# A change to a kernel

A Trainium2 kernel in raw Bass. Each change is traced through the code before it is run; then its result is given, and at the end why.

## The inputs

From the reference program:

~~~python
D_MODEL = 1024
BATCH = 1
SEQ = 1024
DEPTH = 1
DEC_BATCH = 8
DEC_SEQ = 1
PAST_LEN = 512
PAGE_SIZE = 128
HEAD_DIM = 64
DIL_GROUPS = ((128, 1), (512, 4), (2048, 16))
HEADS_PER_GROUP = 4
N_ATTN_HEADS = HEADS_PER_GROUP * len(DIL_GROUPS)
ATTN_W = N_ATTN_HEADS * HEAD_DIM
ATTN_OUT_W = HEADS_PER_GROUP * HEAD_DIM
STRIDE_STEPS = 128
CHUNK = 128
SG_GROUPS = 4
SG_GROUP_W = 128
SG_W = SG_GROUPS * SG_GROUP_W
D_FF = -(-8 * D_MODEL // (3 * 256)) * 256
IN_W = 3 * ATTN_W + 2 * SG_W + 2 * D_MODEL
EPS = 1e-6
SCALE = HEAD_DIM ** -0.5
NEG = -1e30
kernel_name = 'gated_dilated_attn_gmlp_decoder_step'
_drawn_inputs = setup_inputs
def setup_inputs(seed: int = 0) -> dict:
    key = jax.random.key(seed)
    ks = jax.random.split(key, 24)
    f32 = jnp.float32
    def nrm(k, shape, scale):
        return jax.random.normal(k, shape, f32) * scale
    def gain(k, shape):
        return 1.0 + 0.05 * jax.random.normal(k, shape, f32)
    cache_len = [min(w, PAST_LEN) for (w, _) in DIL_GROUPS]
    return {
        'x_prompt': nrm(ks[0], (BATCH, SEQ, D_MODEL), 1.0),
        'x_sample': nrm(ks[1], (DEC_BATCH, DEC_SEQ, D_MODEL), 1.0),
        'cache_win0': nrm(ks[2], (DEPTH, DEC_BATCH, cache_len[0], 2, HEADS_PER_GROUP, HEAD_DIM), 1.0),
        'cache_win1': nrm(ks[3], (DEPTH, DEC_BATCH, cache_len[1], 2, HEADS_PER_GROUP, HEAD_DIM), 1.0),
        'cache_win2': nrm(ks[4], (DEPTH, DEC_BATCH, cache_len[2], 2, HEADS_PER_GROUP, HEAD_DIM), 1.0),
        'g_mix_pre': gain(ks[5], (DEPTH, D_MODEL)),
        'g_mix_post': gain(ks[6], (DEPTH, D_MODEL)),
        'g_ffn_pre': gain(ks[7], (DEPTH, D_MODEL)),
        'g_ffn_post': gain(ks[8], (DEPTH, D_MODEL)),
        'w_in': nrm(ks[9], (DEPTH, D_MODEL, IN_W), D_MODEL ** -0.5),
        'ln_v_g': gain(ks[10], (DEPTH, SG_W)),
        'ln_v_b': nrm(ks[11], (DEPTH, SG_W), 0.02),
        'w_sg': nrm(ks[12], (DEPTH, SG_GROUPS, CHUNK, CHUNK), 0.5 * CHUNK ** -0.5),
        'b_sg': 1.0 + nrm(ks[13], (DEPTH, SG_GROUPS, CHUNK), 0.1),
        'w_proj_attn': nrm(ks[14], (DEPTH, ATTN_OUT_W, D_MODEL), ATTN_OUT_W ** -0.5),
        'w_proj_sg': nrm(ks[15], (DEPTH, SG_W, D_MODEL), SG_W ** -0.5),
        'w_out': nrm(ks[16], (DEPTH, D_MODEL, D_MODEL), D_MODEL ** -0.5),
        'w_gate': nrm(ks[17], (DEPTH, D_MODEL, D_FF), D_MODEL ** -0.5),
        'w_up': nrm(ks[18], (DEPTH, D_MODEL, D_FF), D_MODEL ** -0.5),
        'w_down': nrm(ks[19], (DEPTH, D_FF, D_MODEL), D_FF ** -0.5),
    }
def setup_inputs(seed=0):
    import zlib
    import numpy as np
    out = dict(_drawn_inputs(seed))
    spreads = {}
    factors = {'ln_v_b': 2.759}
    for name, (base, spread) in spreads.items():
        noise = np.random.default_rng([zlib.crc32(name.encode()), seed]).standard_normal(out[name].shape)
        drawn = base * np.exp(spread * noise) if base else spread * noise
        out[name] = __import__('jax').numpy.asarray(drawn.astype(out[name].dtype))
    for name, factor in factors.items():
        out[name] = (out[name] * factor).astype(out[name].dtype)
    return out
~~~

## The kernel

This version passes the check below. Parts that the changes do not touch are left out, as marked.

~~~python
from contextlib import ExitStack
import concourse.bass as bass
from concourse import mybir
ALU = mybir.AluOpType
ACT = mybir.ActivationFunctionType
F32 = mybir.dt.float32
F32R = mybir.dt.float32r
BF16 = mybir.dt.bfloat16
I32 = mybir.dt.int32
P = 128
D = 1024
KD = D // P
SEQ = 1024
NS = 8
NT = SEQ + NS
# ... lines 16 to 40 left out
FG = 4
ROUNDS = KF // FG
RG = (0, 3 * P, 6 * P)
NG = (3 * P, 3 * P, NT - 6 * P)
# ... lines 45 to 59 left out
class Steps:
    def __init__(self, eng, sem):
        self.eng, self.sem, self.n, self.term = eng, sem, 0, 0
    def mark(self, ins):
        ins.then_inc(self.sem, 1)
        self.n += 1
    def link(self, ins):
        ins.then_inc(self.sem, 1)
        self.n += 1
        self.eng.wait_ge(self.sem, self.term + self.n)
# ... lines 70 to 74 left out
def build(nc, A, O):
    ctx = ExitStack()
    sem = lambda name: ctx.enter_context(nc.semaphore(name))
    base = (nc.sbuf_base + 31) // 32 * 32
    RB = KD * NT * 4
    R = [base + RB * i for i in range(5)]
    W = base + 5 * RB
    R4 = base + 4 * RB
    X = R4 + RB
    W = nc.sbuf_usable_end // 32 * 32 - 6 * 4096
    XEND = W
    def at(name, shape, dt, off):
        n = 4 if dt in (F32, F32R, I32) else 2
        for s in shape[1:]:
            n *= s
        assert off + n <= nc.sbuf_usable_end, (name, off, n)
        return nc.alloc_sbuf_tensor_at(name, shape, dt, offset=off), off + (n + 31) // 32 * 32
    with ctx:
        w_raw = [at(f"w_raw{i}", [P, 8 * P], F32, W + 4096 * i)[0] for i in range(2)]
        w_hi = [at(f"w_hi{i}", [P, 8 * P], F32R, W + 4096 * (2 + i))[0] for i in range(2)]
        w_lo = [at(f"w_lo{i}", [P, 8 * P], F32R, W + 4096 * (4 + i))[0] for i in range(2)]
        h_hi, _ = at("h_hi", [P, KD, NT], F32R, R[0])
        h_lo, _ = at("h_lo", [P, KD, NT], F32R, R[1])
        xn, _ = at("xn", [P, 8, D], F32, R[0])
        oa_lo, _o = at("oa_lo", [P, 2, NT], F32R, R[3])
        p67, _o = at("p67", [P, 2, NT], F32, _o)
        f_hi = [at(f"f_hi{g}", [P, KD, NG[g]], F32R, R[1] + 4 * KD * RG[g])[0] for g in range(3)]
        mb, _ = at("mb", [P, KD, NT], F32, R[2])
        m_hi, _ = at("m_hi", [P, KD, NT], F32R, R[2])
        a_hi, _o = at("a_hi", [P, FG, NT], F32R, R[2])
        a_lo, _ = at("a_lo", [P, FG, NT], F32R, _o)
        d_hi = [at(f"d_hi{i}", [P, 8 * P], F32R, R[2] + 2 * NT * 4 + 4096 * i)[0] for i in range(2)]
        d_lo = [at(f"d_lo{i}", [P, 8 * P], F32R, R[2] + (FG + 2) * NT * 4 + 4096 * i)[0] for i in range(2)]
        uv, _ = at("uv", [P, 8, NT], F32, R[3])
        ob_hi, _o = at("ob_hi", [P, 4, NT], F32R, R[3])
        ob_lo, _ = at("ob_lo", [P, 4, NT], F32R, _o)
        m_lo, _ = at("m_lo", [P, KD, NT], F32R, R[4])
        y2, _ = at("y2", [P, KD, NT], F32, R[4])
        g_pre, _o = at("g_pre", [P, D], F32, R[2])
        lnvg, _o = at("lnvg", [P, SGW], F32, _o)
        lnvb, _o = at("lnvb", [P, SGW], F32, _o)
        bsg, _o = at("bsg", [P, 4, P], F32, _o)
        wsg, _o = at("wsg", [P, 4, P], F32, _o)
        wsT, _o = at("wsT", [P, 4, P], F32, _o)
        vc, _o = at("vc", [P, 4, P], F32, _o)
        vt, _o = at("vt", [P, SGW], F32, _o)
        mixt, _o = at("mixt", [P, 4, P], F32, _o)
        w00, _o = at("w00", [NS, 8], F32, _o)
        vw, _o = at("vw", [NS, SGW], F32, _o)
        iot, _o = at("iot", [P, 256], I32, _o)
        iom, _o = at("iom", [P, 256], I32, _o)
        gpack, _o = at("gpack", [KD, P], F32, _o)
        assert _o <= R[3]
        oaT, _o = at("oaT", [P, 2, NT], F32, R[3])
        pr_at = _o
        pr, _o = at("pr", [P, 2, 768], F32, _o)
        prT_at = _o
        prT, _o = at("prT", [P, 2, 6, P], F32, _o)
        ob, _o = at("ob", [P, 2, 8, P], F32, _o)
        gt, _o = at("gt", [P, 2, TG], F32, _o)
        assert _o <= R[4]
        srow, _ = at("srow", [4, SEQ], F32, prT_at)
        wb, _ = at("wb", [P, 2, 8, P], F32, pr_at)
        cv, _o = at("cv", [P, 24, 256], F32, R[3] + 2 * NT * 4)
        assert _o <= R[4]
        qk, _o = at("qk", [P, 6, NT], F32, R4)
        vtok, _o = at("vtok", [P, 24, P], F32, _o)
        kst, _ = at("kst", [P, 13, P], F32, _o)
        vT, _o = at("vT", [P, GROUPS, NT], F32, _o)
        VTO = _o + 256
        ga, _o = at("ga", [P, 6, NT], F32, R4)
        oa_hi, _ = at("oa_hi", [P, 2, NT], F32R, _o)
        qb = [at(f"qb{i}", [P, AW], F32, _o + 4 * AW * i)[0] for i in range(2)]
        kraw, _ = at("kraw", [P, 8, 256], F32, R4 + 4 * NT * 4)
        _o += 4 * AW * 2
        assert _o <= X
        f_lo = [at(f"f_lo{g}", [P, KD, NG[g]], F32R, R[3] + 4 * KD * RG[g])[0] for g in range(3)]
        xin = [at(f"xin{i}", [P, D], F32, R4 + 4096 * i)[0] for i in range(8)]
        xins, _ = at("xins", [P, D], F32, X)
        m_far, _o = at("m_far", [P, 2, 256], BF16, XEND - 3648)
        sqkv, _o = at("sqkv", [P, 2, 9, NS], F32, _o)
        st_at, _o = at("st_at", [P, 2, 8, 4], F32, _o)
        mx, _o = at("mx", [P, 2, 2], F32, _o)
        sn, _o = at("sn", [P, 8, 4], F32, _o)
        wt, _o = at("wt", [P, 4, 8, 2], F32, _o)
        ident, _o = at("ident", [P, P], F32, _o)
        gains, _o = at("gains", [P, KD], F32, _o)
        stat, _o = at("stat", [P, 64], F32, _o)
        assert _o <= XEND and XEND - 3648 >= VTO, (_o, XEND)
        kq, _o = at("kq", [P, 2, 256], F32, X)
        ov, _ = at("ov", [P, 2, 256], F32, X)
        qz, _o = at("qz", [P, 2, 3, NS, 2], F32, _o)
        sst, _o = at("sst", [P, 2, 96], F32, _o)
        ssr, _o = at("ssr", [32, 320], F32, _o)
        spT, _o = at("spT", [P, 6, 32], F32, _o)
        smask, _o = at("smask", [32, 3, NS], F32, _o)
        svt, _o = at("svt", [NS, 3, 2, 256], F32, _o)
        qtok, _o = at("qtok", [NS, GROUPS, 256], F32, _o)
        qb.append(at("qb2", [P, AW], F32, _o)[0])
        assert _o <= XEND - 3648
        xs, _o = at("xs", [P, D], F32, X)
# ... lines 176 to 181 stand in the diff
        t1a, _ = at("t1a", [P, D], F32, last1)
        t1b, _ = at("t1b", [P, D], F32, last1 + 4 * KD * NG[2] - 4096)
        t3a, _ = at("t3a", [P, D], F32, last3)
        t3b, _ = at("t3b", [P, D], F32, last3 + 4096)
        tb = [(tA, tB, t1b), (t3a, t3b, t1a), (tA, tB, t1b)]
        tz = [at(f"tz{i}", [P, D], F32, R[1] + 4096 * i)[0] for i in range(3)]
        two = [nc.alloc_psum_tensor(name, [P, 1024], F32) for name in ("bank", "bankC", "psAB", "psT")]
        half = [[x[:, 512 * i:512 * i + 512] for i in range(2)] for x in two]
        bank, psT = [half[0][0], half[0][1], half[1][0]], half[3]
# ... lines 191 to 194 left out
        psY = [bank, [psA, psB, psC]]
        psZ = [psT, psR]
        psZ = [psZ[t % 2] for t in range(7)] + [bank[0:2], [bank[2], psC]]
        psZ2 = [two[3 - t % 2] for t in range(7)] + two[0:2]
        gbank = bank[0:2]
        psS = [[psA, psB], [psC, bank[2]]]
        q_rows = nc.dram_tensor("q_rows", (NS, AW), F32).ap()
        w_in_s = [sem(f"w_landed{i}") for i in range(2)]
        w_hi_s, w_lo_s = sem("w_hi_done"), sem("w_lo_done")
        full = [sem(f"bank_full{i}") for i in range(3)]
        free = [sem(f"bank_free{i}") for i in range(3)]
        dve_s, act_s, pool_s = sem("dve_step"), sem("act_step"), sem("pool_step")
        x_in = [sem(f"x_landed{i}") for i in range(9)]
        eps_s = sem("eps_written")
        gpre_in, small_in, gains_in = sem("g_pre_landed"), sem("small_landed"), sem("gains_landed")
        ident_s, masks_s, gains_t, gains_s = sem("ident_done"), sem("masks_done"), sem("gains_turned"), sem("gains_done")
        x_sq, x_v, x_sd, x_h, x_t, x_hi, x_lo = [sem("x_" + s) for s in (
            "squared", "var", "sd", "scaled", "turned", "hi", "lo")]
        uv_s = sem("uv_copied")
        tril_s, ws_t, ws_c = sem("w_sg_masked"), sem("w_sg_turned"), sem("w_sg_copied")
        ln_u, ln_v, ln_t, ln_var, ln_sd, ln_n, ln_mix, ln_o, ln_hi, ln_lo, ln_w, ln_wt = [sem("ln_" + s) for s in (
            "gelu_u", "gelu_v", "turned", "var", "sd", "normalised", "mixed", "gated", "hi", "lo", "weighted", "wturned")]
        sgv_out = sem("sg_v_stored")
        kv_t, kv_d = sem("kv_turned"), sem("kv_stored")
        kv_c = [sem("kv_copied_act"), sem("kv_copied_dve")]
        at_s, at_m, at_p, at_t0, at_t1, at_c0, at_c1, at_pv, at_o, at_gu = [sem("at_" + s) for s in (
            "scores", "max", "probs", "turned0", "turned1", "copied0", "copied1", "pv", "out", "gated")]
        mg_t, mg_a, mg_d, mg_p, mg_r, mg_e, mg_w, mg_o, mg_done = [sem("merge_" + s) for s in (
            "near_turned", "copied_act", "copied_dve", "near_in_place", "exponents", "exp", "sum", "sum_turned", "done")]
        q_out = sem("s_query_stored")
        sk_in = [sem(f"k_cache_landed{i}") for i in range(8)]
        sq_in = [sem(f"s_query_landed{i}") for i in range(3)]
        sv_in = sem("v_cache_landed")
        s_ov, s_ot = sem("s_pv_copied"), sem("s_pv_turned")
        s_qz, s_kq, s_sc, s_self, s_sst, s_rows, s_ssr, s_exp, s_pn, s_pt, s_ptc, s_pv, s_oa, s_nt, s_nc, s_out = [
            sem("s_" + s) for s in ("queries", "k_times_q", "scores", "self", "scores_out", "rows", "rows_out",
                                    "exp", "probs", "probs_turned", "probs_out", "pv", "o_out", "new_turned", "new_out",
                                    "new_stored")]
        oa_h, oa_s, m_t, m_h, m_l, ga_s = sem("oa_hi"), sem("oa_lo"), sem("m_sum"), sem("m_hi"), sem("m_lo"), sem("ga_tanh")
        xr_in, row_in = [sem(f"x_again{i}") for i in range(9)], sem("gain_row_landed")
        y_full, y_free = [[sem(f"y1_{name}{h}") for h in range(2)] for name in ("full", "free")]
        wo_unit, y_sq, y_v, y_sd = sem("w_out_unit_used"), sem("y1_squared"), sem("y1_var"), sem("y1_sd")
# ... lines 237 to 242 stand in the diff
        block = ctx.enter_context(nc.Block())
        tgc = [slice(TG * t, TG * t + TG) for t in range(3)]
        tgf = [slice(RG[g], RG[g] + NG[g]) for g in range(3)]
        tok = [slice(P * t, P * t + rows_of(t)) for t in range(9)]
        TILES_OF = (3, 6, 9)
        def chunks(w, r0, kc, c0, width):
            return w[r0:r0 + kc * P, bass.ds(c0, width)].rearrange("(k p) c -> p k c", p=P)
# ... lines 250 to 255 left out
        def _(sp):
            w_in = A["w_in"][0]
            def load_w(u, par, src, kc):
                if not isinstance(u, int) or u >= 2:
                    sp.wait_ge(w_lo_s, u - 1)
                sp.dma_start(w_raw[par][:].rearrange("p (k c) -> p k c", k=kc), src).then_inc(w_in_s[par], 16)
            xp = A["x_prompt"][0].rearrange("(t p) d -> t p d", p=P)
            x_s = A["x_sample"].rearrange("b s d -> (b s) d")
            for t in range(8):
                sp.dma_start(xin[t][:], xp[t]).then_inc(x_in[t], 16)
                if t == 0:
                    sp.dma_start(g_pre[:], A["g_mix_pre"][0:1, :].broadcast_to([P, D])).then_inc(gpre_in, 16)
# ... lines 268 to 288 left out
            def store_kv(pair):
                sp.wait_ge(kv_c[0], 5 * (pair + 1))
                sp.wait_ge(kv_c[1], 5 * (pair + 1))
                for g, name in enumerate(("kv_prompt_g0", "kv_prompt_g1", "kv_prompt_g2")):
                    for kv in range(2):
                        dst = O[name][0, 0, :, kv, 2 * pair:2 * pair + 2, :].rearrange("s h d -> s (h d)")
                        src = vtok if kv else kst
                        if g == 0:
                            sp.dma_start(dst, src[:, 7 if kv else 12, :]).then_inc(kv_d, 16)
                            continue
# ... lines 299 to 336 left out
            sp.dma_start(grow[:], A["g_mix_post"][0:1, :].broadcast_to([P, D])).then_inc(row_in, 16)
# ... lines 338 to 357 left out
            sp.dma_start(grow[:], A["g_ffn_post"][0:1, :].broadcast_to([P, D])).then_inc(row_in, 16)
# ... lines 359 to 380 left out
        def _(pe):
            mm = nc.tensor.matmul
# ... lines 383 to 389 left out
            def job(m, par, b, tg, kc, width, hi, lo, out=None, wait=True, aside=None):
                if wait:
                    pe.wait_ge(free[tg], m + 1)
                for k in range(kc):
                    if aside and k in aside:
                        aside[k]()
                    ws = slice(width * k + P * b, width * k + P * b + P)
# ... lines 397 to 409 left out
            def first_job(n):
# ... lines 411 to 416 left out
                job(j, j, 0, tg, 8, P, h_hi, h_lo, bank[n % 3], wait=False)
# ... lines 418 to 430 left out
            turn(psC[:, 0:KD], gpack[:, :]).then_inc(gains_t, 1)
# ... lines 432 to 652 left out
            def sample_pv():
                pe.wait_ge(s_ptc, 3)
                pe.wait_ge(sv_in, 16 * 24)
                for q, ps in ((0, psB), (1, psC)):
                    for g in range(GROUPS - 1):
                        for c in range(4):
                            mm(ps[32 * c:32 * c + 32, 0:256], spT[:, g, :], cv[:, 3 * (4 * q + c) + g, :],
                               start=(g == 0), stop=False)
                for q, ps in ((0, psB), (1, psC)):
                    for c in range(4):
                        mm(ps[32 * c:32 * c + 32, 0:256], spT[0:32, 2, :], cv[0:32, 3 * (4 * q + c) + 2, :],
                           start=False, stop=True)
                for g in range(GROUPS):
                    ins = mm(psA[0:32, 256:512], spT[0:NS, 3 + g, :], svt[:, g, 1, :], start=(g == 0), stop=(g == 2))
# ... lines 667 to 691 left out
            def f_turn(g, k):
                if k == 0:
                    pe.wait_ge(f_tok, 3 * g + 3)
                if 8 * g + k >= 2:
                    pe.wait_ge(f_l, 8 * g + k - 1)
                for i in range(3):
                    rows = rows_of(3 * g + i)
                    ins = turn(psT[k % 2][:, P * i:P * i + rows], tb[g][i][0:rows, P * k:P * k + P])
                ins.then_inc(f_t, 1)
# ... lines 701 to 706 stand in the diff
                    mm(out, m_lo[:, k, tok[t]], w_hi[par][:, ws], start=False, stop=False)
                    ins = mm(out, m_hi[:, k, tok[t]], w_lo[par][:, ws], start=False, stop=(k == KD - 1))
                return ins
            for g in range(3):
                for n in range(8):
                    h, q = n // 4, n % 4
                    u = U0["wo"] + 8 * g + n
                    pe.wait_ge(w_lo_s, u + 1)
                    if g == 0 and h == 0:
                        pe.wait_ge(m_l, 6 * q + 6)
                    for i in range(3):
                        if q == 0 and g:
                            pe.wait_ge(y_free[h], 3 * g - 2 + i)
# ... lines 720 to 728 left out
            def f_job(out, par, tg, aside={}):
                for k in range(KD):
                    if k in aside:
                        f_turn(2, aside[k])
                    ws = slice(P * k, P * k + P)
                    for w, x in ((w_hi, f_hi), (w_hi, f_lo), (w_lo, f_hi)):
                        ins = mm(out[:, 0:NG[tg]], w[par][:, ws], x[tg][:, k, :], start=(k == 0 and w is w_hi and x is f_hi),
                                 stop=(k == KD - 1 and w is w_lo))
                ins.then_inc(full[tg], 1)
            def d_job(out, hi, lo, tg, kc, at):
                for k in range(kc):
                    ws = at(k)
                    mm(out[:, 0:NG[tg]], hi[:, ws], a_hi[:, k, tgf[tg]], start=(k == 0), stop=False)
                    mm(out[:, 0:NG[tg]], hi[:, ws], a_lo[:, k, tgf[tg]], start=False, stop=False)
                    ins = mm(out[:, 0:NG[tg]], lo[:, ws], a_hi[:, k, tgf[tg]], start=False, stop=(k == kc - 1))
# ... lines 744 to 748 left out
            for s in range(2 * len(HEAD)):
# ... lines 750 to 753 left out
                if s < 3:
                    pe.wait_ge(y_free[0], 7 + s)
                else:
                    wait_head(s - 3)
                f_job(bank[s % 3], u % 2, tg, ASIDE.get(s, {}))
            def gate_up(i, js):
                for j in js:
                    for e in range(2):
                        pe.wait_ge(w_lo_s, UF + 12 * i + 2 * j + e + 1)
                        for tg in range(3):
# ... lines 764 to 766 left out
                            f_job(bank[tg], e, tg)
# ... lines 768 to 791 left out
            for n, (kind, tg, b) in enumerate(TAIL):
# ... lines 793 to 813 left out
                else:
                    par = "gu".index(kind)
                    pe.wait_ge(w_lo_s, U0["tail"] + 3 + par)
# ... lines 817 to 822 left out
        def _(act):
            fn = nc.scalar.activation
            def split(u, par, m_used):
                act.wait_ge(w_in_s[par], 16 * (u // 2 + 1) if isinstance(u, int) else u)
                if m_used is not None:
                    act.wait_ge(full[2], m_used)
                fn(w_hi[par][:], w_raw[par][:], ACT.Copy).then_inc(w_hi_s, 1)
            def split_in(u0, per, i, j, m_used):
                u = u0 + j + 2
                par = u % 2
# ... lines 833 to 837 left out
                act.wait_ge(w_in_s[par], 16 * (u // 2 + 1) + 8 * per * i)
                act.wait_ge(full[2], m_used)
                fn(w_hi[par][:], w_raw[par][:], ACT.Copy).then_inc(w_hi_s, 1)
            def square(t):
# ... lines 842 to 845 left out
                fn(uv[0:rows, 2 + t % 6, 0:D], src[0:rows, :], ACT.Square, accum_out=stat[0:rows, t:t + 1]).then_inc(x_sq, 1)
            def x_high(t):
                n = P if t < 8 else NS
                act.wait_ge(x_t, t + 1)
                for a in range(2):
                    fn(h_hi[:, 4 * a:4 * a + 4, P * t:P * t + n], by4(psX[t % 2][a][:, :], n), ACT.Copy).then_inc(x_hi, 1)
            def first_copies(tg, js=(0, 1)):
                for j in js:
                    act.wait_ge(full[tg], j + 1)
                    fn(uv[:, j, tgc[tg]], bank[(2 * tg + j) % 3][:, 0:TG], ACT.Copy).then_inc(free[tg], 1)
            def rms(t):
                rows = P if t < 8 else NS
                act.wait_ge(x_v, t + 1)
                fn(stat[0:rows, 18 + t:19 + t], stat[0:rows, 9 + t:10 + t], ACT.Sqrt).then_inc(x_sd, 1)
# ... lines 860 to 898 left out
            fn(gains[:], psC[:, 0:KD], ACT.Copy).then_inc(gains_s, 1)
            act.wait_ge(ws_t, 1)
            fn(wsT[:, :, :].rearrange("p g t -> p (g t)"), psT[0][:, :], ACT.Copy).then_inc(ws_c, 1)
            with act.Fori(1, 4) as i:
                for j in range(2):
                    for tg in range(3):
                        act.wait_ge(full[tg], 2 * i + j + 1)
                        fn(uv[:, 2 * i + j, tgc[tg]], bank[tg][:, 0:TG], ACT.Copy).then_inc(free[tg], 1)
# ... lines 907 to 924 left out
            def kv_copy(pair):
                for a in range(0, 10, 2):
                    act.wait_ge(kv_t, 10 * pair + a + 1)
                    out = vtok[:, 4 * a:4 * a + 4] if a < 6 else kst[:, 4 * (a - 6):4 * (a - 6) + 4]
                    fn(out, by4(psK[a % 4][:, :]), ACT.Copy).then_inc(kv_c[0], 1)
# ... lines 930 to 939 left out
            for j in range(9):
# ... lines 941 to 944 left out
                fn(stat[0:rows, 40:41], stat[0:rows, 39:40], ACT.Sqrt).then_inc(ln_sd, 1)
# ... lines 946 to 950 left out
                fn(ob_hi[:, :, P * j:P * j + n], mixt[:, :, 0:n], ACT.Copy).then_inc(ln_hi, 1)
# ... lines 952 to 954 left out
            with act.Fori(0, 2) as i:
                for j in range(2):
                    for b in range(2):
                        for tg in range(3):
                            m = 4 * i + 2 * j + b
                            act.wait_ge(full[tg], M0["pb"] + m + 1)
                            fn(mb[:, m, tgc[tg]], bank[tg][:, 0:TG], ACT.Copy, scale=0.5).then_inc(free[tg], 1)
                    split_in(U0["pb"], 2, i, j, M0["pb"] + 4 * i + 2 * j + 2)
            def attention(pair, U, M):
                def probs(T, e):
# ... lines 965 to 967 left out
                    for kind, cols in enumerate((slice(256 - n0, 256), slice(256, 256 + 2 * w))):
                        ins = fn(pr[:, e, cols], pr[:, e, cols], ACT.Exp, scale=SCALE, bias=st_at[:, kind, T, e:e + 1],
                                 accum_out=st_at[:, kind, T, 2 + e:3 + e])
                    ins.then_inc(at_p, 1)
                def copy0(T, e):
# ... lines 973 to 977 left out
                    fn(prT[:, e, 0:half, :], by4(psT[0][:, :])[:, 0:half], ACT.Copy).then_inc(at_c0, 1)
                def copy1(T, e):
# ... lines 980 to 982 left out
                    fn(prT[:, e, half:nb, :], by4(psT[1][:, :])[:, 0:nb - half], ACT.Copy).then_inc(at_c1, 1)
# ... lines 984 to 1006 left out
            def merge_copy(pair):
                act.wait_ge(mg_t, 2 * pair + 1)
                fn(srow[:, 0:512], psA[0:4, :], ACT.Copy).then_inc(mg_a, 1)
# ... lines 1010 to 1027 left out
            def oa_high(tg):
                act.wait_ge(mg_done, 4)
                act.wait_ge(s_kq, 24)
                fn(oa_hi[:, :, tgc[tg]], oaT[:, :, tgc[tg]], ACT.Copy).then_inc(oa_h, 1)
            act.wait_ge(kv_d, 16 * 52)
            for j in range(6):
                for tg in range(3):
# ... lines 1035 to 1037 left out
                    fn(ga[:, j, tgc[tg]], bank[tg][:, 0:TG], ACT.Tanh, scale=0.5).then_inc(free[tg], 1)
                    if (j, tg) == (3, 2):
                        act.wait_ge(s_ssr, 1)
                        fn(ssr[:, 0:312], ssr[:, 0:312], ACT.Exp, scale=SCALE, bias=stat[0:32, 53:54],
                           accum_out=stat[0:32, 54:55]).then_inc(s_exp, 1)
# ... lines 1043 to 1052 left out
            def m_high(k):
                act.wait_ge(m_t, k + 1)
                fn(m_hi[:, k // 3, tgc[k % 3]], m_part(k), ACT.Copy).then_inc(m_h, 1)
            def pa_copy(k):
                act.wait_ge(full[k % 3], M0["pa"] + k // 3 + 1)
                fn(m_part(k), bank[k % 3][:, 0:TG], ACT.Copy).then_inc(free[k % 3], 1)
# ... lines 1059 to 1069 left out
            for k in range(18, 24):
# ... lines 1071 to 1074 left out
                fn(gt[:, k % 2, :], bank[tg][:, 0:TG], ACT.Tanh, scale=0.5).then_inc(free[tg], 1)
# ... lines 1076 to 1079 left out
                g, h, q = (w - 2) // 8, (w - 2) % 8 // 4, (w - 2) % 4
                if q == 3:
                    act.wait_ge(y_full[h], 3 * g + 3)
                else:
                    act.wait_ge(wo_unit, 6 * g + 3 * h + q + 1)
                split(U0["wo"] + w, w % 2, None)
            def y_first(g, i):
                t, rows, T = 3 * g + i, rows_of(3 * g + i), tb[g][i]
# ... lines 1088 to 1099 stand in the diff
                act.wait_ge(y_v, g + 1)
                fn(stat[:, 9:12], stat[:, 6:9], ACT.Sqrt, scale=1.0 / D, bias=stat[:, 62:63]).then_inc(y_sd, 1)
            def x1_square(g, i):
                t, rows = 3 * g + i, rows_of(3 * g + i)
                act.wait_ge(x1_s, t + 1)
                fn(tb[g][i][0:rows, :], x_rows(t), ACT.Square, accum_out=stat[0:rows, 15 + i:16 + i]).then_inc(x1_q, 1)
                act.wait_ge(x1_q, t + 1)
                fn(stat[0:rows, 18 + i:19 + i], stat[0:rows, 15 + i:16 + i], ACT.Sqrt, scale=1.0 / D, bias=stat[0:rows, 62:63]
                   ).then_inc(x1_sd, 1)
            def f_scale(g, i):
                t, rows = 3 * g + i, rows_of(3 * g + i)
                act.wait_ge(x1_r, t + 1)
                fn(tb[g][i][0:rows, :], x_rows(t), ACT.Copy, scale=stat[0:rows, 21 + i:22 + i]).then_inc(f_tok, 1)
            def f_high(g, k):
                act.wait_ge(f_t, 8 * g + k + 1)
                fn(f_hi[g][:, k, :], psT[k % 2][:, 0:NG[g]], ACT.Copy, scale=gains[:, k:k + 1]).then_inc(f_h, 1)
            def silu(m, tg, src, n):
# ... lines 1117 to 1119 left out
                fn(sg[:, tgf[tg]], src[:, 0:NG[tg]], ACT.Silu).then_inc(free[tg], 1)
            def a_high(m, j, tg):
                act.wait_ge(free[tg], m + 2)
                fn(a_hi[:, j, tgf[tg]], sg[:, tgf[tg]], ACT.Copy).then_inc(ff_h, 1)
            for g in range(3):
# ... lines 1125 to 1146 left out
                for k in range(KD):
# ... lines 1148 to 1151 left out
            def head_silu(s):
                j, tg, u, n = head_at(s)
                silu(M0["ffn"] + n, tg, bank[s % 3], None if n < 2 else
# ... lines 1155 to 1195 left out
            def split_ff(i, j, m):
# ... lines 1197 to 1199 left out
                fn(w_hi[j % 2][:], w_raw[j % 2][:], ACT.Copy).then_inc(w_hi_s, 1)
# ... lines 1201 to 1221 left out
            def split_down(j):
                act.wait_ge(w_in_s[j], 16 * ((U0["tail"] + 4) // 2 + 1))
                fn(d_hi[j][:], w_raw[j][:], ACT.Copy).then_inc(w_hi_s, 1)
            def at_bank(job):
                return bank[TAIL.index(job) % 3]
            def z_square(t):
# ... lines 1228 to 1230 left out
                fn(y2[0:rows, :, to:to + P], psZ2[t][0:rows, :].rearrange("p (k n) -> p k n", k=KD), ACT.Square,
                   accum_out=stat[0:rows, c:c + 1]).then_inc(z_sq, 1)
# ... lines 1233 to 1255 left out
        def _(dve):
# ... lines 1257 to 1261 left out
            v.memset(stat[:, 62:63], EPS).then_inc(eps_s, 1)
            def lo_split(u, par):
                dve.wait_ge(w_hi_s, u + 1)
                v.tensor_tensor(w_lo[par][:], w_raw[par][:], w_hi[par][:].bitcast(F32), ALU.subtract).then_inc(w_lo_s, 1)
            def lo_in(u0, per, i, j):
                par = (u0 + j) % 2
# ... lines 1268 to 1284 left out
            def scaled(t):
# ... lines 1286 to 1290 left out
                v.scalar_tensor_tensor(src[0:rows, :], src[0:rows, :], stat[0:rows, 27 + t:28 + t], g_pre[0:rows, :],
                                       ALU.mult, ALU.mult).then_inc(x_h, 1)
# ... lines 1293 to 1323 left out
            v.tensor_scalar(m_far[:, 1, :], iom[:], 0.0, NEG, ALU.is_gt, ALU.mult).then_inc(far_s, 1)
# ... lines 1325 to 1336 left out
            for c in range(9):
# ... lines 1338 to 1341 left out
                v.tensor_scalar(stat[0:n, 39:40], stat[0:n, 37:38], EPS, None, ALU.add).then_inc(ln_var, 1)
# ... lines 1343 to 1348 left out
                v.tensor_tensor(vt[0:n, :], vt[0:n, :], lnvb[0:n, :], ALU.add).then_inc(ln_n, 1)
# ... lines 1350 to 1358 left out
                if c < 8:
                    st.link(v.tensor_tensor(mixt[:], by4(psA[:, :]), bsg[:], ALU.add))
                    v.tensor_tensor(mixt[:], mixt[:], uv[:, 0:4, cols], ALU.mult).then_inc(ln_o, 1)
                else:
                    v.tensor_tensor(mixt[:, :, 0:n], by4(psA[:, :], n), uv[:, 0:4, cols], ALU.mult).then_inc(ln_o, 1)
# ... lines 1364 to 1373 left out
            def attention(pair, U, M):
                def maxima(T, e):
# ... lines 1376 to 1387 left out
                    v.tensor_scalar(st_at[:, :, T, e], mx[:, e, :], -SCALE, None, ALU.mult).then_inc(at_m, 1)
                def gated(q):
                    part = mb[:, 4 * pair + q // 3, tgc[q % 3]]
                    dve.wait_ge(free[q % 3], M + q // 3 + 2)
                    v.scalar_tensor_tensor(part, gt[:, q % 2, :], 1.0, part, ALU.add, ALU.mult).then_inc(at_gu, 1)
# ... lines 1393 to 1416 left out
            def merge_copy(pair):
                dve.wait_ge(mg_t, 2 * pair + 2)
                v.tensor_copy(srow[:, 512:SEQ], psB[0:4, :]).then_inc(mg_d, 1)
# ... lines 1420 to 1436 left out
            def merge_sum(pair):
# ... lines 1438 to 1440 left out
                for a in range(2):
                    dve.wait_ge(mg_o, 4 * pair + a + 1)
                    part = apart[:, 2 * a:2 * a + 2]
                    st.mark(v.tensor_tensor(part, part, psT[a][:, :].rearrange("p (r h i) -> p r h i", r=2, h=2), ALU.mult))
                for a in range(2):
                    dve.wait_ge(mg_o, 4 * pair + a + 3)
                    part = ob[:, 1, 4 * a:4 * a + 4, :].rearrange("p t i -> p (t i)")
# ... lines 1448 to 1451 left out
                for h in range(2):
                    half = slice(512 * h, 512 * h + 512)
                    v.tensor_tensor(oaT[:, pair, half].rearrange("p (i r) -> p i r", r=4),
                                    near[:, half].rearrange("p (i r) -> p i r", r=4),
                                    far[:, :, h, :].rearrange("p r i -> p i r"), ALU.add).then_inc(mg_done, 1)
# ... lines 1457 to 1485 left out
            def k_scores(kk):
# ... lines 1487 to 1492 left out
                v.tensor_tensor(kq[0:ck, kk % 2, :], kraw[0:ck, kk % 8, :], qb[n % 3][0:ck, 256 * g:256 * g + 256], ALU.mult).then_inc(s_kq, 1)
# ... lines 1494 to 1499 left out
            for j in range(6):
# ... lines 1501 to 1506 left out
                if j == 3:
# ... lines 1508 to 1514 left out
                    v.tensor_scalar(stat[0:32, 53:54], stat[0:32, 55:56], -SCALE, None, ALU.mult).then_inc(s_ssr, 1)
                    dve.wait_ge(s_exp, 1)
                    st.link(v.reciprocal(stat[0:32, 56:57], stat[0:32, 54:55]))
                    v.tensor_scalar(ssr[:, 0:312], ssr[:, 0:312], stat[0:32, 56:57], None, ALU.mult).then_inc(s_pn, 1)
# ... lines 1519 to 1528 left out
                if j == 5:
# ... lines 1530 to 1532 left out
                    st.link(v.tensor_copy(sst[:, 0, 0:64], psT[1][:, 0:64]))
                    for p in range(2):
                        for q in range(2):
                            for e in range(2):
                                hd, at_n = slice(HD * e, HD * e + HD), SEQ + 4 * q
                                first = P * (2 * q + p) + 16 * q + 2 * p + e
                                own = 32 * p + 16 * q + 2 * p + e
                                v.tensor_tensor(oaT[hd, p, at_n:at_n + 4], psT[0][hd, first:first + 109:36],
                                                sst[hd, 0, own:own + 13:4], ALU.add).then_inc(s_oa, 1)
# ... lines 1542 to 1546 left out
            def merge_product(k):
                if k < 18:
                    dve.wait_ge(full[k % 3], M0["pa"] + k // 3 + 1)
                    v.scalar_tensor_tensor(m_part(k), m_part(k), 1.0, bank[k % 3][:, 0:TG], ALU.add, ALU.mult
                                           ).then_inc(free[k % 3], 1)
                else:
                    dve.wait_ge(free[k % 3], M0["gc"] + k // 3 - 6 + 2)
                    v.scalar_tensor_tensor(m_part(k), gt[:, k % 2, :], 1.0, m_part(k), ALU.add, ALU.mult).then_inc(ga_s, 1)
            def merge_total(k):
# ... lines 1556 to 1559 left out
                v.scalar_tensor_tensor(m_part(k), m_part(k), 0.5, mb[:, k // 3, tgc[k % 3]], ALU.mult, ALU.add).then_inc(m_t, 1)
# ... lines 1561 to 1578 left out
            def y_var(g):
                dve.wait_ge(y_sq, 3 * g + 3)
                v.tensor_tensor(stat[:, 6:9], stat[:, 0:3], stat[:, 3:6], ALU.add).then_inc(y_v, 1)
            def y_factor(g):
                dve.wait_ge(y_sd, g + 1)
                st.link(v.reciprocal(stat[:, 12:15], stat[:, 9:12]))
            def x1_term(g, i):
                t, rows, T = 3 * g + i, rows_of(3 * g + i), tb[g][i]
                if t == 0:
# ... lines 1588 to 1595 stand in the diff
                dve.wait_ge(y_free[1], t + 1)
                v.tensor_tensor(x_rows(t), x_rows(t), T[0:rows, :], ALU.add).then_inc(x1_s, 1)
            def x1_factor(g, i):
                t, rows = 3 * g + i, rows_of(3 * g + i)
                dve.wait_ge(x1_sd, t + 1)
                v.reciprocal(stat[0:rows, 21 + i:22 + i], stat[0:rows, 18 + i:19 + i]).then_inc(x1_r, 1)
            def f_low(g, k):
                dve.wait_ge(f_h, 8 * g + k + 1)
                v.scalar_tensor_tensor(f_lo[g][:, k, :], psT[k % 2][:, 0:NG[g]], gains[:, k:k + 1],
                                       f_hi[g][:, k, :].bitcast(F32), ALU.mult, ALU.subtract).then_inc(f_l, 1)
            def product(m, tg, src):
                dve.wait_ge(full[tg], m + 1)
                dve.wait_ge(free[tg], m + 1)
                v.tensor_tensor(sg[:, tgf[tg]], src[:, 0:NG[tg]], sg[:, tgf[tg]], ALU.mult).then_inc(free[tg], 1)
            def y2_add(m, c, tg, src, first=False):
                dve.wait_ge(full[tg], m + 1)
                part = y2[:, c, tgf[tg]]
                if first:
                    v.tensor_copy(part, src[:, 0:NG[tg]]).then_inc(free[tg], 1)
                else:
                    v.tensor_tensor(part, part, src[:, 0:NG[tg]], ALU.add).then_inc(free[tg], 1)
# ... lines 1617 to 1622 stand in the diff
                    x1_add(g - 1, 0)
                lo_out(8 * g + 2)
                if g:
                    x1_term(g - 1, 1)
                    x1_factor(g - 1, 0)
                    x1_add(g - 1, 1)
                lo_out(8 * g + 3)
                if g:
                    x1_term(g - 1, 2)
                    x1_factor(g - 1, 1)
                    x1_add(g - 1, 2)
                lo_out(8 * g + 4)
                if g:
# ... lines 1636 to 1641 stand in the diff
                    if g:
                        f_low(g - 1, k)
# ... lines 1644 to 1649 stand in the diff
            x1_term(2, 0)
            x1_add(2, 0)
            x1_term(2, 1)
            x1_add(2, 1)
            x1_factor(2, 0)
            x1_term(2, 2)
            x1_add(2, 2)
# ... lines 1657 to 1674 left out
            def ffn_round(i, first):
                for j in range(first, FG):
                    lo_split(UF + 12 * i + 2 * j + 2, 0)
                    for tg in range(3):
                        product(M0["ffn"] + 16 * i + 2 * j + 1, tg, bank[tg])
                    lo_split(UF + 12 * i + 2 * j + 3, 1)
                for j in range(4):
                    for b in range(2):
                        for tg in range(3):
                            y2_add(M0["ffn"] + 16 * i + 8 + 2 * j + b, 2 * j + b, tg, bank[tg],
# ... lines 1685 to 1691 left out
            for tg in range(3):
                product(M + 1, tg, bank[tg])
# ... lines 1694 to 1697 left out
            def at_bank(job):
                return bank[TAIL.index(job) % 3]
# ... lines 1700 to 1702 left out
            def z_half(t, a):
                rows, c, n = rows_of(t), 42 + t, Z_ORDER.index(t)
                T = [tA, tB][t % 2] if t < 6 else tz[t - 6]
                if a == 0:
                    dve.wait_ge(z_sd, n + 1)
                    st.link(v.reciprocal(stat[0:rows, c:c + 1], stat[0:rows, c - 9:c - 8]))
# ... lines 1709 to 1712 left out
                ins = v.scalar_tensor_tensor(T[0:rows, 512 * a:512 * a + 512], psZ[t][a][0:rows, :], stat[0:rows, c:c + 1],
                                             grow[0:rows, 512 * a:512 * a + 512], ALU.mult, ALU.mult)
# ... lines 1715 to 1721 left out
            def z_sum(t):
                dve.wait_ge(z_e, Z_ORDER.index(t) + 1)
                v.tensor_tensor(x_rows(t), x_rows(t), tz[t - 6][0:rows_of(t), :], ALU.add).then_inc(z_s[0], 1)
# ... lines 1725 to 1757 left out
        def _(pool):
            g_ = nc.gpsimd
            st = Steps(pool, pool_s)
            st.link(g_.memset(ident[:], 0.0))
            g_.affine_select(out=ident[:], in_=ident[:], compare_op=ALU.not_equal, fill=1.0, base=0, pattern=[[-1, P]],
                             channel_multiplier=1).then_inc(ident_s, 1)
            pool.wait_ge(small_in, 96)
            for g in range(4):
                g_.affine_select(out=wsg[:, g, :], in_=wsg[:, g, :], compare_op=ALU.is_ge, fill=0.0, base=0,
                                 pattern=[[-1, P]], channel_multiplier=1).then_inc(tril_s, 1)
            def keep(t, base_, pattern, mult):
                return g_.affine_select(out=t, in_=t, compare_op=ALU.is_ge, fill=NEG, base=base_, pattern=pattern,
                                        channel_multiplier=mult)
            g_.iota(iot[:], pattern=[[-1, 256]], base=P, channel_multiplier=1).then_inc(iota_s, 1)
            st.link(g_.memset(m_far[:, 0, :], 0.0))
            st.link(keep(m_far[:, 0, :], P, [[-1, 256]], 1))
            st.link(keep(m_far[:, 0, :], 0, [[1, 256]], -1))
# ... lines 1775 to 1778 left out
            st.link(g_.memset(smask[:], 0.0))
            st.link(g_.affine_select(out=smask[:], in_=smask[:], compare_op=ALU.is_ge, fill=NEG, base=0,
                                     pattern=[[0, 3], [-4, NS]], channel_multiplier=1))
            g_.affine_select(out=smask[:], in_=smask[:], compare_op=ALU.is_ge, fill=NEG, base=3,
# ... lines 1783 to 1805 left out
                load_query(n)
            load_keys(range(23, 24))
            pool.wait_ge(mg_done, 4)
            pool.wait_ge(at_gu, 26)
            load_values(range(24))
            def m_part(k):
                return (ga[:, k // 3] if k < 18 else p67[:, k // 3 - 6])[:, tgc[k % 3]]
            for k in range(24):
# ... lines 1814 to 1819 stand in the diff
                                 ALU.subtract).then_inc(ff_l, 1)
            for n, (j, tg, u) in enumerate(HEAD):
                a_low(j, tg, n)
            for j in range(2, FG):
                for tg in range(3):
                    a_low(j, tg, 3 * j + tg)
            for i in range(1, ROUNDS):
                for j in range(FG):
# ... lines 1828 to 1831 left out
            def z_add(t):
                pool.wait_ge(z_e, Z_ORDER.index(t) + 1)
                T = [tA, tB][t % 2] if t < 6 else tz[t - 6]
                g_.tensor_tensor(x_rows(t), x_rows(t), T[0:rows_of(t), :], ALU.add).then_inc(z_s[1], 1)
# ... lines 1836 to 1844 left out
_OUTS = [("y_prompt", (1, SEQ, D)), ("y_sample", (NS, 1, D)),
# ... lines 1846 to 1849 left out
def kernel(**inputs):
# ... lines 1851 to 1863 left out
    return tuple(r.results[0][f"out_{name}"] for name, _ in _OUTS)
~~~

## The check

Each version is built for the chip and then run in the instruction-level simulator with its race detector on. The run must end, and the outputs must be finite and agree with the reference within bounds. A version can fail by a data race, a semaphore race, a deadlock, NaN or inf, wrong values, a read of memory that it has not written, or a refusal by the build. The simulator fills memory that was never written with NaN and refuses most reads of bytes that still belong to an earlier tile. The race detector takes semaphore waits and drains, with what follows from them, as order. Queue order serves between TensorE's matmuls and transposes, except in the row-tile case below; on another engine it does not order a compute instruction's write after an earlier compute instruction's read, whatever the distance. It also counts as data races, when nothing orders them, two engines on one PSUM bank and 32-partition quadrant, reads included; two matmuls from different row tiles of one tiling mode into one bank and quadrant; and two Pool instructions in which different Q7 cores both read or both write the same 16 partitions, the cores being counted from each operand's start partition. A wait on an engine's compute instruction covers its earlier compute instructions. Most reads of SBUF or PSUM bytes last written under another tensor's name are refused, padding included.

## Change 1, to the kernel above

~~~diff
--- before.py
+++ after.py
@@ -176,6 +176,7 @@
         grow, _o = at("grow", [P, D], F32, _o)
         tA, _o = at("tA", [P, D], F32, _o)
         tB, _o = at("tB", [P, D], F32, _o)
+        m_dec, _ = at("m_dec", [P, KD, 40], F32R, _o)
         sg, _o = at("sg", [P, NT], F32, _o)
         assert _o <= XEND - 3648 + 1024, (_o, XEND)
         last1, last3 = R[1] + 4 * KD * RG[2], R[3] + 4 * KD * RG[2]
@@ -237,6 +238,7 @@
         x1_s, x1_q, x1_sd, x1_r = sem("x1_done"), sem("x1_squared"), sem("x1_sd"), sem("x1_factor")
         f_tok, f_t, f_h, f_l = sem("f_scaled"), sem("f_turned"), sem("f_hi"), sem("f_lo")
         iota_s, far_s = sem("iota_done"), sem("m_far_started")
+        md_s, y8_low, y8_sum = sem("m_dec_done"), sem("y1_dec_low_copied"), sem("y1_dec_summed")
         ff_h, ff_l = sem("ff_hi"), sem("ff_lo")
         z_turn, z_sq, z_sd, z_e, z_out = [sem("z_" + s) for s in ("turned", "squared", "sd", "scaled", "stored")]
         z_s = [sem("z_done_dve"), sem("z_done_pool")]
@@ -701,6 +703,15 @@
             def wo_tile(g, h, q, i, par):
                 t = 3 * g + i
                 out = psY[h][i][0:rows_of(t), :]
+                if t == 8:
+                    if (h, q) == (0, 0):
+                        pe.wait_ge(md_s, 1)
+                    both = psY[h][i][0:40, :]
+                    k, ws = 2 * q, [slice(512 * b, 512 * b + 512) for b in range(2)]
+                    mm(both, m_dec[:, k, :], w_hi[par][:, ws[0]], start=(k == 0), stop=False)
+                    mm(out, m_hi[:, k, tok[t]], w_lo[par][:, ws[0]], start=False, stop=False)
+                    mm(out, m_hi[:, k + 1, tok[t]], w_lo[par][:, ws[1]], start=False, stop=False)
+                    return mm(both, m_dec[:, k + 1, :], w_hi[par][:, ws[1]], start=False, stop=(k + 2 == KD))
                 for b in range(2):
                     k, ws = 2 * q + b, slice(512 * b, 512 * b + 512)
                     mm(out, m_hi[:, k, tok[t]], w_hi[par][:, ws], start=(k == 0), stop=False)
@@ -1088,12 +1099,21 @@
                 act.wait_ge(y_full[0], t + 1)
                 if t == 0:
                     act.wait_ge(s_out, 48)
+                if t == 8:
+                    fn(T[0:NS, 0:512], bank[i][32:40, :], ACT.Copy).then_inc(y8_low, 1)
+                    return
                 fn(T[0:rows, 512:D], bank[i][0:rows, :], ACT.Square, accum_out=stat[0:rows, i:i + 1])
                 fn(T[0:rows, 0:512], bank[i][0:rows, :], ACT.Copy).then_inc(y_free[0], 1)
             def y_second(g):
                 for i in range(3):
                     t, rows, T = 3 * g + i, rows_of(3 * g + i), tb[g][i]
                     act.wait_ge(y_full[1], t + 1)
+                    if t == 8:
+                        fn(T[0:NS, 512:D], psY[1][i][32:40, :], ACT.Copy).then_inc(y8_low, 1)
+                        act.wait_ge(y_free[0], 9)
+                        act.wait_ge(y8_sum, 1)
+                        fn(sg[0:NS, 0:D], T[0:NS, :], ACT.Square, accum_out=stat[0:NS, i:i + 1]).then_inc(y_sq, 1)
+                        continue
                     act.wait_ge(y_free[0], t + 1)
                     fn(T[0:rows, 512:D], psY[1][i][0:rows, :], ACT.Square, accum_out=stat[0:rows, 3 + i:4 + i]).then_inc(y_sq, 1)
             def y_root(g):
@@ -1588,8 +1608,13 @@
                     dve.wait_ge(row_in, 16)
                 r = stat[0:rows, 12 + i:13 + i]
                 st.mark(v.scalar_tensor_tensor(T[0:rows, 0:512], T[0:rows, 0:512], r, grow[0:rows, 0:512], ALU.mult, ALU.mult))
-                v.scalar_tensor_tensor(T[0:rows, 512:D], psY[1][i][0:rows, :], r, grow[0:rows, 512:D], ALU.mult, ALU.mult
+                second = psY[1][i][0:rows, :] if t < 8 else T[0:rows, 512:D]
+                v.scalar_tensor_tensor(T[0:rows, 512:D], second, r, grow[0:rows, 512:D], ALU.mult, ALU.mult
                                        ).then_inc(y_free[1], 1)
+            def dec_sum(h):
+                part = tb[2][2][0:NS, 512 * h:512 * h + 512]
+                dve.wait_ge(y8_low, h + 1)
+                v.tensor_tensor(part, part, psY[h][2][0:NS, :], ALU.add).then_inc(y8_sum if h else y_free[0], 1)
             def x1_add(g, i):
                 t, rows, T = 3 * g + i, rows_of(3 * g + i), tb[g][i]
                 dve.wait_ge(xr_in[t], 16)
@@ -1617,6 +1642,8 @@
             for g in range(3):
                 if g:
                     y_var(g - 1)
+                    if g == 2:
+                        st.link(v.memset(stat[0:NS, 5:6], 0.0))
                     lo_out(8 * g + 1)
                     y_factor(g - 1)
                     x1_term(g - 1, 0)
@@ -1636,6 +1663,8 @@
                     x1_factor(g - 1, 2)
                 lo_out(8 * g + 5)
                 lo_out(8 * g + 6)
+                if g == 2:
+                    dec_sum(0)
                 for k in range(KD):
                     if k in (3, 6):
                         lo_out(8 * g + 6 + k // 3)
@@ -1644,6 +1673,7 @@
             def head_product(s):
                 j, tg, u, n = head_at(s)
                 product(M0["ffn"] + n, tg, bank[s % 3])
+            dec_sum(1)
             y_var(2)
             lo_out(25)
             y_factor(2)
@@ -1814,6 +1844,10 @@
                 pool.wait_ge(m_h, k + 1)
                 g_.tensor_tensor(m_lo[:, k // 3, tgc[k % 3]], m_part(k), m_hi[:, k // 3, tgc[k % 3]].bitcast(F32),
                                  ALU.subtract).then_inc(m_l, 1)
+            pool.wait_ge(m_l, 24)
+            for r in range(4):
+                g_.tensor_copy(m_dec[:, :, NS * r:NS * r + NS], m_hi[:, :, SEQ:NT])
+            g_.tensor_copy(m_dec[:, :, 32:40], m_lo[:, :, SEQ:NT]).then_inc(md_s, 1)
             def a_low(j, tg, g3):
                 pool.wait_ge(ff_h, g3 + 1)
                 g_.tensor_tensor(a_lo[:, j, tgf[tg]], sg[:, tgf[tg]], a_hi[:, j, tgf[tg]].bitcast(F32),
~~~

### Trace

1. Hunks in order.
- a. New SBUF tensor `m_dec` [P, 8, 40] F32R, 1280 bytes per partition. `_o` is not advanced, so it lies over the first 320 columns of `sg`.
- b. New semaphores `md_s`, `y8_low`, `y8_sum`.
- c. PE `wo_tile`, t = 8: four matmuls per q into `psY[h][2]`, on partitions 0:40 and 0:8, after a wait on `md_s`.
- d. ACT `y_first`, t = 8: copies `bank[2][32:40]` to T[0:8, 0:512], increments `y8_low`, no `y_free[0]`.
- e. ACT `y_second`, t = 8: copies `psC[32:40]` to T[0:8, 512:D], then a Square of T into `sg[0:8, 0:D]` with accumulator `stat[0:8, 2]`.
- f. DVE `x1_term` reads T for t = 8; new `dec_sum(h)`.
- g. DVE memset of `stat[0:8, 5:6]` at g = 2; calls `dec_sum(0)` and `dec_sum(1)`.
- h. Pool: five copies into `m_dec`, the last increments `md_s`.

2. Names for t = 8: g = 2, i = 2, rows 8, T = `tb[2][2]` = `t1b`, `psY[0][2]` = `bank[2]`, `psY[1][2]` = `psC`. The lines defining `psC` are left out.

3. Are the Pool reads ordered? The loop increments `m_l` 24 times, each after `pool.wait_ge(m_h, k + 1)`. `pool.wait_ge(m_l, 24)` therefore covers all of `m_lo` and, through `m_h` = 24, all of `m_hi`. Columns 1024:1032 are written by then.

4. The Pool writes. r = 0..3 fill columns 0:8, 8:16, 16:24, 24:32 and the last copy fills 32:40, so all 40 columns are written under the name `m_dec`. The five outputs are disjoint. Every operand starts at partition 0 with 128 partitions, so each Q7 core keeps its own 16 partitions. `md_s` sits on the last copy, and a wait on it covers the earlier four. F32R as a Pool output matches `m_lo`; as a copy input without bitcast, the Trainium skill does not say.

5. Who used these bytes earlier? `m_dec` starts at X + 4·4096 = X + 16384 (xs, grow, tA, tB). The earlier layout at X adds up as kq 2048, qz 384, sst 768, ssr 1280, spT 768, smask 96, svt 6144, qtok 3072: `qb2` starts at X + 14560 and, with AW of 768 words, ends at X + 17632. `m_dec` covers X + 16384 to X + 17664, which overlaps `qb2`. DVE reads it in `k_scores` (`s_kq`). `oa_high` waits `s_kq` 24 on ACT, `m_high` follows, and Pool waits `m_h`. That chain puts the reads before the write. `vT` ends inside R4 (`VTO`), clear of this range.

6. PE accumulation. At q = 0, k = 0 the first matmul has start on partitions 0:40, which touches quadrants 0 and 1 and writes both. Later matmuls add: 0:8 gets hi·w_hi + hi·w_lo for k and k+1, 32:40 gets lo·w_hi. At q = 3, k = 6, `k + 2 == KD` gives stop. All k in 0..7 are used once per term. The contraction spans 128 rows in every matmul, so there is one row tile. The sum of rows 0:8 and 32:40 equals the old three-term product.

7. PSUM readers of `bank[2]`. ACT reads partitions 32:40 after `y_full[0]` ≥ 9. DVE `dec_sum(0)` reads 0:8 after `y8_low` ≥ 1, hence after the matmuls and the ACT copy. The ACT copy has input start 32 and output start 0, both quadrant starts. `dec_sum` has one PSUM input and one SBUF input, which is legal.

8. `y_free[0]` now gets its ninth increment from DVE. Can it come before ACT's eighth? `dec_sum(0)` waits `y8_low` 1, an ACT instruction later than the copies for t = 6, 7, and the wait covers them. The order of increments is fixed. PE's `y_free[0], 7 + s` at s = 2 waits for 9, which covers both readers of `bank[2]`.

9. `y8_low` waits. Value 1 is the `y_first` copy and value 2 the `y_second` copy, both from ACT, in order. `dec_sum(1)` follows the copy of the second half; the Square waits `y_free[0]` 9 and `y8_sum` 1, so both halves of T are summed first.

10. Deadlock? `dec_sum(0)` stands after `lo_out(22)`. Group 2, h = 0 uses units 16..19, whose splits precede it. `y_first(2, 2)` needs only `y_full[0]` 9. Its place on the ACT queue against the split of units 23 and 24 is left out; `lo_out(23)` comes after `dec_sum(0)`, and a split waiting on `wo_unit` for unit 21 needs only `lo_out(21)`, already issued. No cycle follows. `dec_sum(1)` precedes `y_var(2)`, which waits `y_sq` 9 from the Square: consistent.

11. Does the first write to `t1b` columns 0:512 change? It happens at the same queue position as the old copy, with the same waits. The copy to columns 512:D comes later than the old Square there. Earlier PE reads of `t1b` in `f_turn(0, ·)` precede the t = 8 matmuls that `y_full` covers.

12. The Square overwrites `sg[0:8, 0:1024]`, over `m_dec`. The last PE read of `m_dec` is the returned matmul at h = 1, q = 3, covered by `act.wait_ge(y_full[1], 9)`. The write follows the read. `sg` is later written by `silu` on ACT: a write after a write on one queue, with `y_sq` waited on by DVE in `y_var(2)` and ACT's subsequent wait on `y_v` in `y_root(2)`. `m_dec` is never read after `sg` is written, unless a `silu` precedes group 2's matmuls; `head_silu` needs PE `f_job`s, which come after the w_out loop.

13. The memset of `stat[0:8, 5:6]`. DVE's `y_var(1)` reads `stat[:, 3:6]`, which includes column 5, and increments `y_v`. The next printed DVE instruction is `st.link(v.memset(stat[0:NS, 5:6], 0.0))`. `link` places its wait after the memset, not before. Between `v.tensor_tensor(stat[:, 6:9], stat[:, 0:3], stat[:, 3:6], ALU.add).then_inc(y_v, 1)` and the memset there is no wait on `y_v`; the hunk prints the call `y_var(g - 1)` and, under `if g == 2:`, the memset right after it. The check states that queue order on an engine other than TensorE does not order a compute instruction's write after an earlier compute instruction's read. The wait that would cover it, `y_sd` ≥ 2 in `y_factor(1)`, comes two calls later. This is an unordered read and write of `stat[0:8, 5]`.

14. Other `stat` accesses. ACT's write of column 5 in `y_second(1)` is covered by `y_sq` ≥ 6. The accumulator write to column 2 follows `y_root(1)`'s wait on `y_v` 2. `y_var(2)` sums column 2 (full row) and zero, which is right. In `x1_term`, the in-place read of T follows `y_sd` 3 and thus `y8_sum`.

15. Weighing. Values, counts and liveness hold on the printed lines. The memset's write after `y_var(1)`'s read is unordered on every schedule. The unproven points, the F32R copy input and the partition shift on ACT, rest on builder behaviour that is not printed. The forecast is a data race on `stat[0:8, 5]` at g = 2.

Verdict before the run: it fails with a data race (chance of passing: 7 in 100).

### Result

The version failed with a data race.

~~~text
RaceCondition: Single-core race (core 0)
WRITE(stat_127) without proper synchronization with prior op READ(stat_127) which is DVE instruction #654, but this WRITE is only synchronized with DVE instructions through #650.
Prior Instruction I-13801 : DVE TensorTensor wait:S[y1_squared]>=6 out=[dt.float32@stat_127_set+6:[[64, 128], [1, 3]]] in=[dt.float32@stat_127_set:[[64, 128], [1, 3]], dt.float32@stat_127_set+3:[[64, 128], [1, 3]]] op=AluOpType.add  update:S[y1_var]++1
Current Instruction I-13802 : DVE Memset out=[dt.float32@stat_127_set+5:[[64, 8], [1, 1]]] mode=Const constant=0  update:S[dve_step]++1
~~~

## Trying a fix

Step 13 found it: the prior instruction, I-13801, is the `TensorTensor` of `y_var(1)`, and I-13802 is the memset of `stat` column 5. The repair must put a completion wait between them; `y_factor(1)` already has one, `y_sd` ≥ 2, so the memset moves behind it.

~~~diff
--- before.py
+++ after.py
@@ -1643,8 +1643,8 @@
                 if g:
                     y_var(g - 1)
+                    lo_out(8 * g + 1)
+                    y_factor(g - 1)
                     if g == 2:
                         st.link(v.memset(stat[0:NS, 5:6], 0.0))
-                    lo_out(8 * g + 1)
-                    y_factor(g - 1)
                     x1_term(g - 1, 0)
                     x1_add(g - 1, 0)
~~~

The Sqrt in `y_root(1)` waits for `y_v` 2 before it increments `y_sd`, so the moved memset follows the read. The link still orders the zero before `y_var(2)`, and no later ACT write touches column 5 on rows 0:8. Counts and space stay the same. The remaining risk is a fault hidden so far, chiefly the place of `y_first(2, 2)` among left-out ACT lines against `dec_sum(0)`, which could stall `f_low(1, k)`. Chance of passing: 80 in 100.

The patched version passed the check.

The run confirms that the race is gone and that no second fault showed, including the stall the forecast guessed at from left-out ACT lines. The patched version was not run on a chip. The patch cures the fault with the existing `y_sd` wait. It keeps the whole change, and the zero is only written later. "The repair must put a completion wait between them" is too narrow: the check also takes a drain as order.

## Why change 1 failed

The deciding rule comes from the check: outside TensorE, queue order does not order a compute instruction's write after an earlier compute instruction's read, whatever the distance. Before the change no printed DVE instruction wrote that column. The printed writers are ACT's accumulator writes, in `square(5)` and in `y_second`. `y_root` waits on `y_v`; that ACT calls it before the next group's writes rests on left-out lines.

Harm on a chip is not settled (not run): the Trainium skill's "VectorE: DVE Perf Modes" measures stale data for a same-engine read after write, which is the other order. Partitions 0:8 of tile t = 5 would lose the second half's share of their sum of squares if the memset overtook the read.

The trace in hindsight. Step 13 decided it. One sentence of step 5 is false: `vT` does not end inside R4. R4 holds 33024 bytes, `qk` takes 24768 and `vtok` 12288, so `vT` starts at X + 4032 and, with GROUPS of 3, ends at X + 16416, over the first 32 bytes of `m_dec`. The lines that read `vT` are left out; the patched version passes with the same layout, so the check found no fault in that overlap. The patch moves only the memset, so the two doubts of step 15, the F32R copy input on Pool and the ACT copy from partitions 32:40 to 0:8, are settled for the build and the simulator only. Among the steps that rested on left-out lines: 5 (AW = 768, the place of `oa_high` before `m_high`), 7 and 12 (where `y_full` is incremented), 8 and 9 (the order of the `y_first` and `y_second` calls), 10 (ACT queue order, `lo_out`), 11 (the place of `f_turn(0, ·)`), 14 (the place of the `y_root(1)` call), and the waits before `silu` in 12.

To carry over. When a change adds a write on any engine but TensorE, check whether an earlier instruction on the same engine reads those bytes, perhaps through a wider slice, and whether a wait that covers that read, or a drain, stands before the write; a helper that waits after its instruction does not supply it.
